# A change to a kernel

A Trainium2 kernel in raw Bass. Each change is traced through the code before it is run; then its result is given, and at the end why.

## The inputs

From the reference program:

~~~python
D_MODEL = 1024
BATCH = 1
SEQ = 256
DEPTH = 1
CHUNK = 64
Q_BLOCK = 128
NORM_EPS = 1e-6
MLA_HEADS = 8
MLA_Q_RANK = 384
MLA_KV_RANK = 256
MLA_NOPE = 64
MLA_ROPE = 32
MLA_QK_DIM = MLA_NOPE + MLA_ROPE
MLA_V = 64
ROPE_THETA = 10000.0
FOX_HEADS = 8
FOX_HEAD_DIM = 64
FOX_WIDTH = FOX_HEADS * FOX_HEAD_DIM
SSM_HEADS = 16
SSM_HEAD_DIM = 64
SSM_INNER = SSM_HEADS * SSM_HEAD_DIM
SSM_GROUPS = 2
SSM_STATE = 128
SSM_CONV = 4
SSM_XBC = SSM_INNER + 2 * SSM_GROUPS * SSM_STATE
D_FF = 2816
FFN_CONV = 3
N_BRANCH = 3
MLA_OUT = MLA_HEADS * MLA_V
MLA_IN = MLA_Q_RANK + MLA_KV_RANK + MLA_ROPE
FOX_IN = 3 * FOX_WIDTH + FOX_HEADS
SSM_IN = SSM_INNER + SSM_XBC + SSM_HEADS
GATE_IN = N_BRANCH * D_MODEL
D_IN = MLA_IN + FOX_IN + SSM_IN + GATE_IN
DEPTH_2 = 2
HEAD_DIM = 64
N_SB_HEADS = 12
SB_WIDTH = N_SB_HEADS * HEAD_DIM
N_MEM_HEADS = 4
MEM_WIDTH = N_MEM_HEADS * HEAD_DIM
MEM_TOKENS = 256
MIX_WIDTH = SB_WIDTH + MEM_WIDTH
POOL_WINDOWS = (2, 4, 8, 16)
SB_BLOCK = 128
def setup_inputs(seed=0):
    out = dict(first_inputs(seed))
    for name, value in second_inputs(seed + 1).items():
        if name != "x":
            out[name + "_2"] = value
    return out
def setup_inputs(seed=0):
    import zlib
    import numpy as np
    out = dict(_drawn_inputs(seed))
    spreads = {}
    factors = {'norm_mix_g': 3.321,
     'b_gate': 8.0,
     'mla_q_norm_g': 8.0,
     'mla_kv_norm_g': 8.0,
     'mla_q_gain': 8.0,
     'mla_k_gain': 8.0,
     'fox_q_gain': 8.0,
     'fox_k_gain': 8.0,
     'ssm_conv_b': 7.439,
     'ssm_D': 45.055,
     'ssm_norm_g': 5.024,
     'norm_ffn_g': 3.937,
     'ffn_conv_b': 8.0,
     'mem_norm_2': 8.0,
     'a_norm_mix_2': 3.907,
     'a_scale_2': 3.93,
     'a_w_mem_kv_2': 2.728,
     'a_norm_ffn_2': 3.438,
     'kv_norm_2': 14.472,
     'b_norm_mix_2': 8.0,
     'b_w_mem_kv_2': 2.925,
     'b_norm_ffn_2': 10.427}
    for name, (base, spread) in spreads.items():
        noise = np.random.default_rng([zlib.crc32(name.encode()), seed]).standard_normal(out[name].shape)
        drawn = base * np.exp(spread * noise) if base else spread * noise
        out[name] = __import__('jax').numpy.asarray(drawn.astype(out[name].dtype))
    for name, factor in factors.items():
        out[name] = (out[name] * factor).astype(out[name].dtype)
    return out
~~~

## The kernel

This version passes the check below. Parts that the changes do not touch are left out, as marked.

~~~python
from collections import Counter
from contextlib import ExitStack
import numpy as np
import concourse.bass as bass
from concourse import mybir
ALU = mybir.AluOpType
ACT = mybir.ActivationFunctionType
AX_X = mybir.AxisListType.X
F32 = mybir.dt.float32
I32 = mybir.dt.int32
F32R = mybir.dt.float32r
P = 128
S = 256
TT = S // P
DM = 1024
KC = DM // P
# ... lines 17 to 23 left out
SSM_XBC = 1536
N_XBC = SSM_XBC // P
SSM_H = 16
# ... lines 27 to 48 left out
def constants():
    at, parts = {}, []
# ... lines 51 to 53 left out
    zero = 0 * one
# ... lines 55 to 87 left out
    first = np.concatenate(parts, 1)
# ... lines 89 to 96 left out
def parameters(i):
    at, parts = {}, []
# ... lines 99 to 114 left out
    both = np.concatenate([cw, cb], 0)
# ... lines 116 to 119 left out
    put("A_log", np.broadcast_to(np.tile(i["ssm_A_log"][0], 2), (P, 2 * SSM_H)))
# ... lines 121 to 167 left out
def load_key(stage, i):
    if stage in ("uk", "uv"):
# ... lines 170 to 172 left out
    if stage == "uq":
        return "uq", i // 2
# ... lines 175 to 182 stand in the diff
    def late(name, groups):
        per = len(groups) // 4
        out = []
        for i in range(4):
            out += groups[per * i:per * i + per] + [("sq", name, i)]
            if i:
                out.insert(len(out) - 1 - (per > 1), ("ns", name, i - 1))
# ... lines 190 to 207 stand in the diff
        n = len(heads)
        out = [("G", *heads[0])]
        for t in range(n + 2):
            out += [("A", *heads[t])] if t < n else []
# ... lines 212 to 217 stand in the diff
        return out
    dense = [("g", "xbc", n) for n in range(6)] + [("g", "z", n) for n in range(4)]
    dense += [(("g", "gate", 4 + n), ("g", "brf", n))[m] for n in range(4) for m in (0, 1)]
    dense += [(("g", "gate", n), ("g", "brm", n))[m] for n in range(4) for m in (0, 1)]
# ... lines 222 to 249 left out
    heads = [("sb", h) for h in range(12)] + [("memb", h) for h in range(4)]
# ... lines 251 to 254 left out
STEPS = order()
# ... lines 256 to 261 left out
    group, load, last, s_use, t_use, o_use, normed, split = {}, {}, {}, {}, {}, {}, {}, {}
# ... lines 263 to 299 left out
SMALL = [s[1] for s in STEPS if s[0] == "nm" and s[1][1:].isdigit() and s[1] != "x1"]
SOFTMAX = ("fox", "mla", "mema", "memb")
GROUP, LOAD, LAST, S_USE, T_USE, O_USE, NORMED, SPLITS = number(STEPS)
# ... lines 303 to 319 left out
        before = BY_LOAD.get(LOAD[key] - RING)
        if before is not None and before not in SPLITS:
# ... lines 322 to 339 left out
def build(nc, cst_at, par_at, x_in, mem_in, pos_in, cst_in, cst2_in, par_in, w, out):
    with ExitStack() as ctx:
        def sb(name, shape, dt=F32):
            return ctx.enter_context(nc.sbuf_tensor(name, shape, dt))
        def sem(name):
            return ctx.enter_context(nc.semaphore(name))
        ring = sb("ring", [P, RING, SLOT])
        w_hi = sb("w_hi", [P, 2, SLOT], F32R)
        w_lo = sb("w_lo", [P, 2, SLOT], F32R)
        cst = sb("cst", [P, cst_in.shape[1]])
        par = sb("par", [P, par_in.shape[1]])
# ... lines 351 to 357 stand in the diff
        mvv = sb("mvv", [P, 2, TT, S])
        fdt = sb("fdt", [P, 4, 48])
        logf = sb("logf", [P, TT, FOX_H])
        adt = sb("adt", [P, TT, SSM_H])
        rT = sb("rT", [P, TT])
        expA = sb("expA", [P, 2 * SSM_H])
        halves = sb("halves", [P, 24 + 5 * N_XBC])
# ... lines 365 to 368 left out
        st = sb("st", [P, 2, 8])
        acc = sb("acc", [P, 2, 2 * S])
        sg = sb("sg", [P, 2, 2 * S])
        def zone():
            z = ExitStack()
            return z, lambda name, shape, dt=F32: z.enter_context(nc.sbuf_tensor(name, shape, dt))
        z, zb = zone()
        merged = zb("merged", [P, KC, S])
        vals = zb("vals", [P, 2, TT, FOX_W])
        fv = vals[:, 0, :, :]
        mv = vals[:, 1, :, :]
        fqk = zb("fqk", [P, 8, S])
        mqk = zb("mqk", [P, 16, S])
# ... lines 382 to 389 stand in the diff
        cqkv = xbc[:, 0:5, :]
        zs = mem
# ... lines 392 to 394 left out
        yssm = mqk[:, 0:8, :]
        gates3 = mqk[:, 8:16, :]
        z.close()
        z, zb = zone()
# ... lines 399 to 404 stand in the diff
        merged_h = zb("merged_h", [P, KC, S], F32R)
        merged_l = zb("merged_l", [P, KC, S], F32R)
        z.close()
        z, zb = zone()
# ... lines 409 to 411 left out
        z, zb = zone()
# ... lines 413 to 421 left out
        z, zb = zone()
# ... lines 423 to 427 left out
        banks = [ctx.enter_context(nc.psum_tensor(f"bank{b}", [P, 512], F32)) for b in range(RING)]
        Sb = [ctx.enter_context(nc.psum_tensor(f"S{b}", [P, 512], F32)) for b in range(2)]
        Tb = ctx.enter_context(nc.psum_tensor("T", [P, 512], F32))
        Ob = ctx.enter_context(nc.psum_tensor("O", [P, 512], F32))
        const_in = sem("const_in")
        x_here = [sem(f"x_here{i}") for i in range(4)]
# ... lines 434 to 437 left out
        s_done, t_done, o_done = sem("s_done"), sem("t_done"), sem("o_done")
# ... lines 439 to 447 left out
        small_ready = sem("small_ready")
        half_ready = sem("half_ready")
# ... lines 450 to 452 left out
        headed = sem("headed")
# ... lines 454 to 462 left out
        rest_in = sem("rest_in")
        head_hi = sem("head_hi")
# ... lines 465 to 470 stand in the diff
        stored = sem("stored")
        padded = sem("padded")
        def C(name, a=0, b=None):
            o, n = cst_at[name]
            which = cst
            if o >= cst.shape[1]:
                which, o = cst2, o - cst.shape[1]
            return which[:, o + a:o + (n if b is None else b)]
# ... lines 479 to 481 left out
        def Pm(name, c=0, p0=0, p1=P):
            o = par_at[name] + c
            return par[p0:p1, o:o + 1]
# ... lines 485 to 487 left out
        def flat(ap):
            return ap.rearrange("p a b -> p (a b)")
# ... lines 490 to 508 left out
        def head_io(k, h):
            hp = 64 * (h % 2)
            c = h // 2
            vs = slice(64 * h, 64 * h + 64)
            if k == "fox":
                return fqk[hp:hp + 64, c, :], fqk[hp:hp + 64, 4 + c, :], fv[:, :, vs], yf[:, c, :]
            if k == "mla":
                return mqk[0:QK, h, :], mqk[0:QK, 8 + h, :], mv[:, :, vs], ym[:, c, :]
            if k == "sb":
                return qk_sb[hp:hp + 64, c, :], qk_sb[hp:hp + 64, 6 + c, :], v_sb[:, :, vs], mix_sb[:, c, :]
            if k == "ssd":
                return None, None, xtok[:, :, vs], yssm[:, c, :]
            layer = 0 if k == "mema" else 1
            to = mixa[:, 6 + c, :] if k == "mema" else mix_sb[:, 6 + c, :]
            return (qma_ if k == "mema" else qm)[hp:hp + 64, c, :], mk[hp:hp + 64, layer, c, :], mvv[:, layer, :, vs], to
        def split_to(name):
            if name == "mixb":
                return [("kv_norm_2", xn2h, xn2l), ("b_norm_mix_2", xh, xl)]
            if name == "x1":
                return [("norm_mix_g", xrh, xrl)]
            return [(norm_io(name)[2], xh, xl)]
        def used(key):
# ... lines 531 to 536 stand in the diff
        def halves_of(wide):
            return (0, wide // 2), (wide // 2, wide)
        def hid_parts(j):
            return (t[:, bass.ds(j, 1), :].rearrange("p o t -> p (o t)") for t in (hid_hi, hid_lo))
        block = ctx.enter_context(nc.Block())
# ... lines 542 to 551 stand in the diff
            done = {("min", 0)}
            def load(key):
                n = LOAD[key]
                src = w["ukv" if key[0] == "ukv" else key[0]][key[1]]
                if n >= RING:
                    before = BY_LOAD[n - RING]
                    sp.wait_ge(*((lo_ready, SPLITS[before] + 1) if before in SPLITS else used(before)))
                sp.dma_start(ring[:, n % RING, 0:src.shape[-1]], src).then_inc(landed[n % RING], 16)
            def ffn_loads(name):
# ... lines 561 to 564 left out
                with sp.Fori(1, NFF // RING) as it:
                    for u in range(RING):
                        sp.wait_ge(lo_ready, it * RING + (q0 + u - RING + 1))
                        sp.dma_start(ring[:, (n0 + u) % RING, :],
                                     src[bass.ds(it * RING + u, 1), :, :].rearrange("o p n -> (o p) n"))\
                          .then_inc(landed[(n0 + u) % RING], 16)
                for j in range(NFF // RING * RING, NFF):
# ... lines 572 to 577 stand in the diff
                    sp.dma_start(flat(mem[:, :, :]), mem_in).then_inc(mem_here, 16)
                elif s[0] == "g":
                    key = load_key(*s[1:])
# ... lines 581 to 584 left out
                elif s[0] == "ffn":
                    ffn_loads(s[1])
                    if s[1] == "1":
                        sp.wait_ge(normed, NORMED["ffn1"] + 4)
                        sp.dma_start(cst2[:, :], cst2_in).then_inc(cst2_here, 16)
            for i in range(4):
                sp.wait_ge(normed, NORMED["last"] + i + 1)
                sp.dma_start(out[:, 2 * i * S:2 * (i + 1) * S], flat(x[:, 2 * i:2 * i + 2, :])).then_inc(stored, 16)
            sp.wait_ge(stored, 64)
        @block.tensor
        def _(pe):
# ... lines 596 to 617 left out
            def three(out, w_of, x_of, ks, wait=None, stationary=True, whole=True, start=True, **kw):
# ... lines 619 to 628 left out
            def staggered(outs, w_of, x_of, first):
                for ks in (range(0, KC - 2), range(KC - 2, KC)):
                    for m, out in enumerate(outs):
# ... lines 632 to 638 stand in the diff
                if first is not None and len(parts) == 2:
                    return staggered([b[0:width, m * S:m * S + S] for m, (_, width) in enumerate(parts)],
                                     lambda m, a, k: W[a][:, k * wide + parts[m][0]:k * wide + sum(parts[m])],
                                     lambda a, k: xs[a][:, k, :], first)
                for m, (c0, width) in enumerate(parts):
                    if half not in (None, m):
# ... lines 645 to 651 stand in the diff
                W = split_parts(load_key(stage, i))
                b = banks[GROUP[stage, i] % RING]
                for tt in range(TT):
                    if half not in (None, tt):
# ... lines 656 to 660 left out
            def feature_major(stage, i, W, kc, wide, parts, src, first=None, kp=P):
                b = banks[GROUP[stage, i] % RING]
                for m, (c0, width, p0) in enumerate(parts):
                    for k in range(kc):
                        if first is not None and m == 0:
                            pe.wait_ge(*first(k))
                        last = mm(b[p0:p0 + width, m * S:m * S + S], W[0:kp, k * wide + c0:k * wide + c0 + width],
                                  src(k), start=(k == 0), stop=(k == kc - 1))
                return last
# ... lines 670 to 683 left out
            two = [(0, P, 0), (P, P, 0)]
            two3 = [(0, P), (P, P)]
            def ahead(i, m, k0):
# ... lines 687 to 690 left out
                if m == 0 and k0 < 6:
                    pe.wait_ge(headed, O_USE["sb", 5 if k0 else 3] + 1)
# ... lines 693 to 712 left out
            def group(stage, i, half=None):
# ... lines 714 to 716 left out
                if ("half", stage, i) in STEPS and half is None:
                    half = 1
# ... lines 719 to 722 left out
                W = ring[:, u % RING, :]
                raw = (xrh, xrl)
                if (stage, i) == ("min", 0):
                    for quarter in range(4):
                        pe.wait_ge(*((lo_ready, 1) if quarter == 3 else (head_low, quarter + 1)))
                        for m in range(2):
                            last = three(banks[g % RING][:, m * S:m * S + S],
                                         lambda a, k: (w_hi, w_lo)[a][:, 0, k * 256 + m * P:k * 256 + (m + 1) * P],
# ... lines 731 to 739 stand in the diff
                    last = feature3(stage, i, P + QK, [(0, P), (P, QK)], None, raw)
                elif stage == "fv":
                    last = token3(stage, i, 256)
                elif stage[:4] == "down":
                    base = FFN_BASE[stage[4]]
                    hidden = lambda k: (up_hid, base + k + 1)
                    for half in range(2):
                        parts = split_parts((stage, 2 * i + half))
# ... lines 748 to 768 left out
                elif stage == "memkv":
                    ms = lambda k: mem[:, k, :]
                    if i % 2 == 0:
                        last = feature_major(stage, i, W, KC, 256, two, ms, after("mem") if i == 0 else None)
# ... lines 773 to 782 stand in the diff
                    last = feature3(stage, i, 256, two3, (lambda k: (merged_lo, k // 2 + 1)) if i == 0 else None,
                                    (merged_h, merged_l))
                elif stage == "qma":
                    last = feature3(stage, i, 256, two3, after("mixa"))
# ... lines 787 to 795 left out
                elif stage == "outa":
                    if i == 0:
                        have("wg", 2)
                        pe.wait_ge(headed, O_USE["mema", 1] + 1)
# ... lines 800 to 806 left out
                elif stage in ("qq", "qmb"):
                    pe.wait_ge(normed, NORMED["mixb"] + KC)
                    last = feature3(stage, i, 256, two3, half=half)
                elif stage == "outb":
                    if i == 0:
                        pe.wait_ge(headed, O_USE["memb", 1] + 1)
# ... lines 813 to 819 left out
            def ffn(name):
                g0, q0 = GROUP["up" + name, 0], SPLITS["up" + name, 0]
                def up(u, it):
# ... lines 823 to 825 left out
                    W = w_hi[:, q % 2, :], w_lo[:, q % 2, :]
                    w_of = lambda m, a, k: W[a][:, k * 256 + m * P:k * 256 + (m + 1) * P]
                    x_of = lambda a, k: (xh, xl)[a][:, k, :]
                    halves = [banks[g % RING][:, m * S:(m + 1) * S] for m in range(2)]
                    if isinstance(it, int) and u == it == 0:
                        staggered(halves, w_of, x_of, after("ffn" + name)).then_inc(grouped, 1)
# ... lines 832 to 863 left out
            def norm_sums(s):
# ... lines 865 to 871 left out
                if name in SMALL:
                    lhs = C("blk") if width == 64 else Cp("ones", 0, QK, 0, QK)
                    half = SMALL.index(name) % 2
# ... lines 875 to 878 left out
            def scores(s):
# ... lines 880 to 891 left out
                if k == "fox":
                    if h == 0:
                        pe.wait_ge(normed, NORMED["f3"] + 1)
# ... lines 895 to 922 left out
            def turn(s):
# ... lines 924 to 940 left out
                blocks = [0, 1, 2] if k in ("fox", "mla") else [0, 2, 1, 3]
                for j, c in enumerate(blocks):
                    last = nc.tensor.transpose(b[:, j * P:(j + 1) * P], pr[:, r, c * P:(c + 1) * P], C("ident"))
                last.then_inc(t_done, 1)
# ... lines 945 to 952 stand in the diff
                    n["weighted"] += 1
                    pe.wait_ge(weighted, n["weighted"])
                if k == "fox" and h == 0:
# ... lines 956 to 960 left out
                if k == "sb" and h % 4 == 0:
                    have("kv", h // 4)
                if k == "ssd" and h == 0:
# ... lines 964 to 970 stand in the diff
                else:
                    last = mm(o[:, P:S], v[:, 1, :], p[:, S:384], start=False, stop=True)
                last.then_inc(o_done, 1)
            pe.wait_ge(const_in, 32)
            for _ in range(12):
                mm(Ob[:, 0:P], C("ones"), C("ones"), start=True, stop=True)
            for s in STEPS:
# ... lines 978 to 1003 left out
                elif s[0] == "xt":
                    b = t_bank(s)
                    pe.wait_ge(finished, 6)
                    for j in range(4):
                        last = nc.tensor.transpose(b[:, j * P:(j + 1) * P],
                                                   xbc[:, 2 * s[1] + j // 2, (j % 2) * P:(j % 2 + 1) * P], C("ident"))
                    last.then_inc(t_done, 1)
# ... lines 1011 to 1017 stand in the diff
                    last.then_inc(t_done, 1)
                elif s[0] == "rt":
# ... lines 1020 to 1031 left out
        def _(act):
# ... lines 1033 to 1044 left out
            def high(raw, q, wait_landed, wait_used=None):
# ... lines 1046 to 1048 left out
                for a, e in halves_of(raw.shape[-1]):
                    A(w_hi[:, q % 2, a:e], raw[:, a:e], ACT.Copy).then_inc(hi_ready, 1)
            def head_high(i):
                act.wait_ge(landed[0] if i == 3 else head_in[i], 16)
                a, e = i * SLOT // 4, (i + 1) * SLOT // 4
                A(w_hi[:, 0, a:e], ring[:, 0, a:e], ACT.Copy).then_inc(hi_ready if i % 2 else head_hi, 1)
# ... lines 1055 to 1061 left out
            def group(stage, i):
# ... lines 1063 to 1070 left out
                if stage in copies:
# ... lines 1072 to 1075 left out
                    if stage == "kv":
                        for tt in range(TT):
                            last = A(v_sb[:, tt, i * S:(i + 1) * S], b[:, tt * S:(tt + 1) * S], ACT.Identity,
                                     bias=C("zero"), scale=rT[:, tt:tt + 1])
# ... lines 1080 to 1087 left out
                    A(to, pair, ACT.Copy).then_inc(free, 1)
                elif stage in ("xbc", "z", "gate"):
# ... lines 1090 to 1099 left out
                    if stage == "xbc":
                        if i == 0:
                            act.wait_ge(half_ready, 1)
                        for m in range(2):
                            c = 2 * i + m
                            last = A(acc[:, r, m * S:(m + 1) * S], b[:, m * S:(m + 1) * S], ACT.Identity,
                                     bias=halves[:, 24 + c:25 + c], scale=half_tap(c, 3))
# ... lines 1107 to 1109 left out
                        A(sg[:, r, :], acc[:, r, :], ACT.Tanh, bias=C("zero")).then_inc(tanhed, 1)
# ... lines 1111 to 1148 left out
            def squares(name, i=None):
# ... lines 1150 to 1172 left out
                if i is None:
                    A(sqr[0:p, 0:ch * S].rearrange("p (c t) -> p c t", c=ch), src[:, 0:ch, :], ACT.Square,
                      bias=Cp("zero", 0, p)).then_inc(squared, 1)
                    return
                if i >= 2:
                    act.wait_ge(sq_added, 3 * n["wide"] + 1)
                A(sqr[:, i % 2 * 2 * S:(i % 2 + 1) * 2 * S], flat(src[:, 2 * i:2 * i + 2, :]), ACT.Square,
                  bias=C("zero")).then_inc(sq_part, 1)
                if name == "last":
                    act.wait_ge(sq_part, 4 * n["wide"] + i + 1)
# ... lines 1183 to 1190 left out
            def norm_rstd(s):
# ... lines 1192 to 1204 left out
                if name == "cq":
                    act.wait_ge(again_t, 4)
                    act.wait_ge(evacuated[GROUP["min2", 0] % RING], GROUP["min2", 0] // RING + 1)
                A(rstd[0:p, 0:cols], lnv[0:p, 0:cols], ACT.Exp, bias=Cp("zero", 0, p), scale=-0.5)\
                    .then_inc(rstd_ready, 1)
            def raw_high(i):
                act.wait_ge(x_here[i], 16)
# ... lines 1212 to 1218 left out
            def head_exp(s):
# ... lines 1220 to 1223 left out
                if k == "ssd":
# ... lines 1225 to 1228 left out
                    A(pr[:, r, 0:384], b[:, 0:384], ACT.Exp, bias=C("zero")).then_inc(s_free[u % 2], 1)
                elif k == "sb":
# ... lines 1231 to 1237 left out
                    A(log, log, ACT.Ln, bias=C("one")).then_inc(exped, 1)
                else:
# ... lines 1240 to 1244 left out
                    for j, (a, e) in enumerate(edges):
                        last = A(pr[:, r, a:e], b[:, a:e] if memory else sc[:, r, a:e], ACT.Exp,
                                 bias=st[:, r, j:j + 1], scale=SC64 if memory else 1.0,
                                 accum_out=st[:, r, 2 + j:3 + j])
                    last.then_inc(s_free[u % 2] if memory else exped, 1)
            def head_turn(s):
# ... lines 1251 to 1254 left out
                if n["heads"] >= 2:
                    act.wait_ge(o_done, n["heads"] - 1)
# ... lines 1257 to 1260 left out
                A(pT[:, r, 0:cols], Tb[:, 0:cols], ACT.Copy).then_inc(t_free, 1)
            def stick_exp(s):
# ... lines 1263 to 1267 left out
                A(pT[:, h % 2, 0:384], pr[:, h % 2, 0:384], ACT.Exp, bias=C("zero")).then_inc(weighted, 1)
            def head_out(s):
                _, k, h = s
                n["heads"] += 1
# ... lines 1272 to 1278 stand in the diff
                def up(j, u, it):
                    g = g0 + u
                    bank, free = banks[g % RING], evacuated[g % RING]
                    r = u % 2
                    def parts():
# ... lines 1284 to 1291 left out
                    if conv:
                        if not (isinstance(j, int) and j < 2):
                            act.wait_ge(hid_t, it * RING + (u - 1))
                        for m in range(2):
                            o = par_at["ffn_conv"] + 4 * m
                            last = A(acc[:, r, m * S:(m + 1) * S], pr[:, r, m * S:(m + 1) * S], ACT.Identity,
                                     bias=par[:, bass.ds(j * 8 + o + 3, 1)], scale=par[:, bass.ds(j * 8 + o + 2, 1)])
# ... lines 1299 to 1301 left out
                    else:
                        A(sg[:, r, 0:S], acc[:, r, 0:S], ACT.Silu, bias=C("zero")).then_inc(up_silu, 1)
                def conv_silu(u, it):
                    act.wait_ge(tapped, it * 2 * RING + (2 * u + 2))
                    A(sg[:, u % 2, 0:S], acc[:, u % 2, 0:S], ACT.Silu, bias=C("zero")).then_inc(up_silu, 1)
# ... lines 1307 to 1310 left out
                        up(it * RING + u, u, it)
                for j in range(NFF // RING * RING, NFF):
# ... lines 1313 to 1325 stand in the diff
                    g = GROUP["min2", 0]
                    act.wait_ge(evacuated[g % RING], g // RING + 1)
                    own(A(mqk[NOPE:QK, 9:16, :], mqk[NOPE:QK, 8, :].unsqueeze(1).to_broadcast([ROPE, 7, S]), ACT.Copy))
# ... lines 1329 to 1352 left out
                elif s[0] == "ft":
                    act.wait_ge(f_y, 1)
                    A(fdt[:, 1, :], fdt[:, 1, :], ACT.Exp, bias=C("zero"), scale=-1.0).then_inc(f_e, 1)
                    act.wait_ge(f_u, 1)
                    A(fdt[:, 3, :], fdt[:, 2, :], ACT.Ln, bias=C("zero")).then_inc(f_l, 1)
                elif s[0] == "rt":
                    act.wait_ge(t_done, T_USE[s] + 1)
                    A(rT[:, :], Tb[:, 0:2 * P:P], ACT.Copy).then_inc(t_free, 1)
# ... lines 1361 to 1370 left out
        def _(dve):
            n = Counter()
            V = nc.vector
            stt = V.scalar_tensor_tensor
# ... lines 1375 to 1385 left out
            def low(raw, q, it, count):
# ... lines 1387 to 1395 left out
            def splits(g, behind=None):
                for key in split_at(g, behind):
# ... lines 1398 to 1400 left out
                    low(ring[:, u % RING, 0:w[key[0]].shape[-1]], q, 0, q + 1)
            def pair(ap, i):
                return flat(ap[:, 2 * i:2 * i + 2, :])
# ... lines 1404 to 1410 stand in the diff
                dve.wait_ge(t_free, use)
                yf_ = y.rearrange("p (t c) -> p t c", t=2)[:, :, 0:FOX_H]
                own(V.tensor_scalar(yf_, yf_, -1.0, None, ALU.mult))
                stt(e, y, -1.0, y, ALU.mult, ALU.max).then_inc(f_y, 1)
                dve.wait_ge(f_e, 1)
                V.tensor_scalar(u, e, 1.0, None, ALU.add).then_inc(f_u, 1)
# ... lines 1417 to 1422 left out
                dve.wait_ge(small_ready, 1)
# ... lines 1424 to 1452 left out
            def merged_low(i):
                dve.wait_ge(merged_hi, i + 1)
                V.tensor_tensor(flat(merged_l[:, 2 * i:2 * i + 2, :]), pair(merged, i),
                                flat(merged_h[:, 2 * i:2 * i + 2, :]), ALU.subtract).then_inc(merged_lo, 1)
            def factor(wide, p=P):
                return rstd[0:p, 0:S].unsqueeze(1).to_broadcast([p, 2, wide])
            def group(stage, i):
# ... lines 1460 to 1490 left out
                if stage == "xbc":
# ... lines 1492 to 1506 left out
                    stt(pair(xbc, i), sg[:, r, :], 1.0, acc[:, r, :], ALU.add, ALU.mult).then_inc(finished, 1)
# ... lines 1508 to 1515 left out
                elif stage in ("brm", "brf", "brs"):
# ... lines 1517 to 1521 left out
                    gate = pair(gates3, i) if stage == "brs" else sg[:, (n["fin"] - 1) % 2, :]
# ... lines 1523 to 1591 left out
            def add_squares(name, i):
# ... lines 1593 to 1601 left out
                V.tensor_tensor(total[:, :], sqr[:, 0:2 * S] if i == 1 else total[:, :],
                                sqr[:, 0:2 * S] if i == 2 else sqr[:, 2 * S:4 * S], ALU.add).then_inc(sq_added, 1)
# ... lines 1604 to 1624 left out
            def again(i):
                def rest(i):
                    dve.wait_ge(again_hi, i + 1)
                    V.tensor_tensor(pair(xl, i), sqr[:, i % 2 * 2 * S:(i % 2 + 1) * 2 * S], pair(xh, i),
                                    ALU.subtract).then_inc(again_lo, 1)
# ... lines 1630 to 1639 left out
            def head_probs(s):
# ... lines 1641 to 1644 left out
                if k == "ssd":
                    dve.wait_ge(s_free[u % 2], u // 2 + 1)
                    if n["heads"] >= 2:
                        dve.wait_ge(o_done, n["heads"])
# ... lines 1649 to 1663 left out
                else:
                    dve.wait_ge(s_done, u + 1)
                    if k in ("mema", "memb"):
                        own(V.tensor_reduce(st[:, r, 0:2], b[:, :].rearrange("p (a t) -> p a t", a=2), AX_X, ALU.max,
                                            negate=True))
                        V.tensor_scalar(st[:, r, 0:2], st[:, r, 0:2], SC64, None, ALU.mult).then_inc(masked, 1)
                        dve.wait_ge(s_free[u % 2], u // 2 + 1)
                        edges = [(0, S), (S, 2 * S)]
                    else:
                        stt(sc[:, r, 0:384], b[:, 0:384], SC64 if k == "fox" else SC_MLA,
                            C("m_fox" if k == "fox" else "m_mla"), ALU.mult, ALU.add).then_inc(s_free[u % 2], 1)
# ... lines 1675 to 1694 left out
            def head_out(s):
                _, k, h = s
                n["heads"] += 1
                if k != "ssd" or h % 2 == 0:
# ... lines 1699 to 1705 stand in the diff
                conv = name == "1"
                g0, n0, q0 = GROUP["up" + name, 0], LOAD["up" + name, 0], SPLITS["up" + name, 0]
                base = FFN_BASE[name]
                def up(j, u, it):
# ... lines 1710 to 1712 left out
                    def parts():
# ... lines 1714 to 1736 left out
                def hidden(j, u, it):
# ... lines 1738 to 1742 left out
                    hi, lo = hid_parts(j)
                    V.tensor_copy(hi, h).then_inc(hid_high, 1)
                    dve.wait_ge(hid_high, it * RING + (base + u + 1))
                    V.tensor_tensor(lo, h, hi, ALU.subtract).then_inc(up_hid, 1)
# ... lines 1747 to 1751 left out
                if conv:
                    dve.wait_ge(up_hid, NFF // RING * RING)
# ... lines 1754 to 1766 stand in the diff
                    softplus()
                elif s[0] == "ffn":
# ... lines 1769 to 1785 left out
                elif s[0] == "rope":
# ... lines 1787 to 1798 left out
                    V.tensor_tensor(part, part, tg[rows, 0, :], ALU.add).then_inc(roped, 1)
                elif s[0] == "cb":
                    u = S_USE[s]
                    dve.wait_ge(s_done, u + 1)
                    V.tensor_tensor(cbm[:, s[1], :], Sb[u % 2][:, 0:384], C("k_incl"), ALU.mult)\
# ... lines 1804 to 1809 stand in the diff
                    head_out(s)
        @block.gpsimd
        def _(pool):
            n = Counter()
            Q = nc.gpsimd
            def decays(s):
                _, k, h = s
# ... lines 1817 to 1823 stand in the diff
                    pool.wait_ge(s_done, S_USE["A", k, h - 2] + 1 if h >= 2 else S_USE["A", "fox", FOX_H - 2 + h] + 1)
                v = logf if k == "fox" else adt
# ... lines 1826 to 1829 left out
            def up(j, u, it):
                r = u % 2
                h = sg[:, r, S:2 * S]
                hi, lo = hid_parts(j)
# ... lines 1834 to 1838 left out
                Q.tensor_tensor(lo, h, hi, ALU.subtract).then_inc(up_hid, 1)
# ... lines 1840 to 1846 left out
def kernel(**inputs):
# ... lines 1848 to 1853 left out
    par_at, par = parameters(i)
# ... lines 1855 to 1868 left out
~~~

## The check

Each version is built for the chip and then run in the instruction-level simulator with its race detector on. The run must end, and the outputs must be finite and agree with the reference within bounds. A version can fail by a data race, a semaphore race, a deadlock, NaN or inf, wrong values, a read of memory that it has not written, or a refusal by the build. The simulator fills memory that was never written with NaN and refuses most reads of bytes that still belong to an earlier tile.

## Change 1, to the kernel above

~~~diff
--- before.py
+++ after.py
@@ -175,8 +175,9 @@
     if stage[:4] == "down":
         return stage, 2 * i + 1
     return stage, i
-SPLIT = ("min", "min2", "fqk", "fv", "xbc", "z", "gate", "brs", "out1", "qma", "pool",
+SPLIT = ("min", "min2", "fqk", "fv", "xbc", "z", "gate", "brm", "brf", "brs", "out1", "qma", "pool",
          "kk", "kv", "qq", "qmb")
+BRANCHES = ("fox", "mla")
 def order():
     def norm(name):
         return [(k, name, i) for i in range(4) for k in ("sq", "ns")] + [("nm", name)]
@@ -190,18 +191,18 @@
         return out
     def down(n):
         return [("g", f"down{n}", c) for c in range(KC)]
-    st = [("raw", 0), ("head", 0), ("raw", 1), ("head", 1), ("sq", "x1", 0), ("raw", 2), ("head", 2), ("sq", "x1", 1)]
-    st += [("raw", 3), ("head", 3), ("sq", "x1", 2), ("sq", "x1", 3), ("first",), ("ns", "x1", 0), ("nm", "x1")]
-    st += [("again", 0), ("again", 1), ("g", "min", 0), ("again", 2), ("again", 3), ("g", "min", 1), ("g", "min2", 0)]
+    st = [(k, i) for i in range(4) for k in ("raw", "head")] + [("first",)] + [("sq", "x1", i) for i in range(4)]
+    st += [("ns", "x1", 0), ("nm", "x1"), ("again", 0), ("again", 1), ("g", "min", 0), ("again", 2), ("again", 3)]
+    st += [("g", "min", 1), ("g", "min2", 0)]
     st += [("rest",), ("sq", "cq"), ("g", "fqk", 0), ("nm", "cq"), ("sq", "ckv"), ("kr",), ("g", "fqk", 1), ("nm", "ckv")]
     st += [("trig", 0), ("sq", "f0"), ("g", "fqk", 2), ("nm", "f0"), ("trig", 1)] + [("sq", "mem", i) for i in range(4)]
     st += [("g", "uq", 0), ("g", "uq", 1), ("sq", "f1"), ("sq", "m0"), ("g", "fqk", 3), ("ns", "mem", 0), ("ns", "mem", 3), ("nm", "mem")]
-    st += [("nm", "f1"), ("ft",), ("trig", 2), ("trig", 3), ("sin",)]
-    st += [("g", "uq", 2), ("nm", "m0"), ("sq", "f2"), ("sq", "m1"), ("g", "uq", 3), ("g", "fv", 0), ("nm", "f2")]
-    st += [("rope", 0), ("nm", "m1"), ("sq", "f3"), ("sq", "m2"), ("g", "fv", 1), ("nm", "f3")]
-    st += [("rope", 1), ("nm", "m2"), ("sq", "m3"), ("g", "memkv", 0), ("rope", 2)]
-    st += [("g", "uk", 0), ("nm", "m3"), ("g", "uk", 1), ("sq", "m4"), ("g", "uk", 2), ("g", "uk", 3), ("rope", 3)]
-    st += [("nm", "m4"), ("sq", "m5"), ("g", "uv", 0), ("g", "uv", 1)]
+    st += [("nm", "f1"), ("ft",), ("trig", 2)]
+    st += [("g", "uq", 2), ("nm", "m0"), ("sq", "f2"), ("sq", "m1"), ("g", "uq", 3), ("g", "fv", 0), ("trig", 3)]
+    st += [("nm", "f2"), ("nm", "m1"), ("sq", "f3"), ("sq", "m2"), ("sin",), ("g", "fv", 1), ("nm", "f3")]
+    st += [("rope", 0), ("sq", "m3"), ("g", "memkv", 0), ("nm", "m2"), ("rope", 1)]
+    st += [("g", "uk", 0), ("nm", "m3"), ("g", "uk", 1), ("sq", "m4"), ("g", "uk", 2), ("g", "uk", 3), ("rope", 2)]
+    st += [("nm", "m4"), ("sq", "m5"), ("g", "uv", 0), ("g", "uv", 1), ("rope", 3)]
     for t in range(5, 8):
         st += [("g", "memkv", t - 4), ("rope", t - 1), ("nm", f"m{t}")] + ([("sq", f"m{t + 1}")] if t < 7 else [])
     def ticks(heads, fill):
@@ -212,6 +213,7 @@
             out += [("D", *heads[t - 2])] if t >= 2 else []
             out += [("C", *heads[t - 1])] if 1 <= t <= n else []
             out += [("B", *heads[t])] if t < n else []
+            out += [("L", *heads[t - 2])] if t >= 2 and heads[t - 2][0] in BRANCHES and heads[t - 2][1] % 2 else []
             out += [("E", *heads[t - 1])] if 1 <= t <= n else []
             out += [("G", *heads[t + 1])] if t + 1 < n else []
             out += fill(t)
@@ -351,7 +353,9 @@
         x = sb("x", [P, KC, S])
         xh = sb("xh", [P, KC, S], F32R)
         xl = sb("xl", [P, KC, S], F32R)
-        sqr = sb("sqr", [P, 4 * S])
+        with ExitStack() as z:
+            sqr = z.enter_context(nc.sbuf_tensor("sqr", [P, 4 * S], F32))
+        yfl = sb("yfl", [P, 4, S], F32R)
         lnv = sb("lnv", [P, 2 * S])
         rstd = sb("rstd", [P, 2 * S])
         mk = sb("mk", [P, 2, 2, S])
@@ -382,8 +386,7 @@
         xbc = zb("xbc", [P, N_XBC, S])
         mem = zb("mem", [P, KC, S])
         cbm = zb("cbm", [P, 2, 384])
-        yf = zb("yf", [P, 4, S])
-        ym = fv.rearrange("p t (a s) -> p (t a) s", a=2)
+        yf = zb("yf", [P, 4, S], F32R)
         pos = sg[:, 0, :].bitcast(I32)
         trig = merged[:, 0:4, :].rearrange("p (a c) t -> p a (c t)", a=2)
         tg = merged[:, 4:8, :].rearrange("p (a c) t -> p a (c t)", a=2)
@@ -399,6 +402,12 @@
         zb("hole0", [P, 3 * KC, S])
         xrh = zb("xrh", [P, KC, S], F32R)
         xrl = zb("xrl", [P, KC, S], F32R)
+        z.close()
+        z, zb = zone()
+        zb("hole2", [P, KC, S])
+        ym = zb("ym", [P, 4, S], F32R)
+        zb("hole3", [P, 20, S])
+        yml = zb("yml", [P, 4, S], F32R)
         z.close()
         z, zb = zone()
         zb("hole1", [P, KC, S])
@@ -465,6 +474,7 @@
         head_in, head_low = [sem(f"head_in{i}") for i in range(3)], sem("head_low")
         sq_part, sq_added = sem("sq_part"), sem("sq_added")
         t_ready, xh_ready = sem("t_ready"), sem("xh_ready")
+        y_high = sem("y_high")
         hid_t, hid_high = sem("hid_t"), sem("hid_high")
         cst2_here = sem("cst2_here")
         tapped = sem("tapped")
@@ -531,6 +541,9 @@
             return (half_done, HALVES[key] + 1) if key in HALVES else (grouped, LAST[key] + 1)
         def sums_bank(name):
             return Tb if name == "ssm" else Sb[S_USE["nm", name] % 2]
+        def o_half(k, h):
+            a = O_USE[k, h // 2] % 2 * S
+            return Ob[:, a:a + S]
         def stick_parts(h):
             both = (sc, G)[h % 2]
             return both[:, 0, 0:384], both[:, 1, 0:384]
@@ -542,10 +555,8 @@
         @block.sync
         def _(sp):
             sp.dma_start(cst[:, 0:EARLY], cst_in[:, 0:EARLY]).then_inc(const_in, 16)
-            sp.dma_start(par[:, :], par_in).then_inc(const_in, 16)
+            sp.dma_start(par[:, 0:KC], par_in[:, 0:KC]).then_inc(const_in, 16)
             for i in range(4):
-                sp.dma_start(flat(x[:, 2 * i:2 * i + 2, :]), x_in[:, i * 2 * S:(i + 1) * 2 * S])\
-                  .then_inc(x_here[i], 16)
                 a = i * SLOT // 4
                 sp.dma_start(ring[:, 0, a:a + SLOT // 4], w["min"][0][:, a:a + SLOT // 4])\
                   .then_inc(landed[0] if i == 3 else head_in[i], 16)
@@ -572,6 +583,7 @@
                     load((stage, j))
             for s in STEPS:
                 if s == ("rest",):
+                    sp.dma_start(par[:, KC:], par_in[:, KC:]).then_inc(rest_in, 16)
                     sp.dma_start(cst[:, EARLY:], cst_in[:, EARLY:]).then_inc(rest_in, 16)
                     sp.dma_start(pos[NOPE:QK, :], pos_in).then_inc(pos_here, 16)
                 elif s == ("sq", "cq"):
@@ -632,7 +644,7 @@
                         last = three(out, lambda a, k: w_of(m, a, k), x_of, ks, first if m == 0 else None,
                                      whole=ks[-1] == KC - 1, start=m == 0, skip_group_check=True)
                 return last
-            def feature3(stage, i, wide, parts, first=None, xs=None, half=None):
+            def feature3(stage, i, wide, parts, first=None, xs=None, half=None, ks=range(KC)):
                 xs = xs or (xh, xl)
                 W = split_parts(load_key(stage, i))
                 b = banks[GROUP[stage, i] % RING]
@@ -645,7 +657,7 @@
                         continue
                     last = three(b[0:width, m * S:m * S + S],
                                  lambda a, k: W[a][:, k * wide + c0:k * wide + c0 + width],
-                                 lambda a, k: xs[a][:, k, :], range(KC), first if m == 0 else None)
+                                 lambda a, k: xs[a][:, k, :], ks, first if m == 0 else None)
                 return last
             def token3(stage, i, wide, first=None, xs=None, half=None):
                 xs = xs or (xh, xl)
@@ -731,9 +743,10 @@
                                          lambda a, k: raw[a][:, k, :], range(2 * quarter, 2 * quarter + 2),
                                          (lambda k: (normed, k // 2 + 1)) if m == 0 else None,
                                          whole=quarter == 3, start=m == 0, skip_group_check=True)
+                elif stage == "min":
+                    feature3(stage, i, 256, two3, None, raw, 0)
                     total_sums(("ns", "x1", 3))
-                elif stage == "min":
-                    last = feature3(stage, i, 256, two3, None, raw)
+                    last = feature3(stage, i, 256, two3, None, raw, 1)
                 elif stage in ("fqk", "xbc", "z", "gate"):
                     last = feature3(stage, i, 256, two3, after("again") if (stage, i) == ("fqk", 0) else None, None, half)
                 elif stage == "min2":
@@ -773,10 +786,10 @@
                     else:
                         last = token_major(stage, i, W, KC, 256, ms)
                 elif stage in ("brm", "brf"):
-                    y, o = (ym, O_USE["mla", 3]) if stage == "brm" else (yf, O_USE["fox", 3])
+                    ys, o = ((ym, yml), O_USE["mla", 3]) if stage == "brm" else ((yf, yfl), O_USE["fox", 3])
                     if i == 0:
                         pe.wait_ge(headed, o + 1)
-                    last = feature_major(stage, i, W, 4, 256, two, lambda k: y[:, k, :])
+                    last = feature3(stage, i, 256, two3, None, ys, ks=range(4))
                 elif stage == "brs":
                     last = feature3(stage, i, 256, two3, after("ssm") if i == 0 else None)
                 elif stage == "out1":
@@ -945,8 +958,8 @@
             def values(s):
                 _, k, h = s
                 _, _, v, _ = head_io(k, h)
-                if h % 2 == 0 and O_USE[k, h // 2] >= 1:
-                    pe.wait_ge(headed, O_USE[k, h // 2])
+                if h % 2 == 0 and O_USE[k, h // 2] >= 2:
+                    pe.wait_ge(headed, O_USE[k, h // 2] - 1)
                 if k in SOFTMAX:
                     pe.wait_ge(t_free, T_USE["C", k, h] + 1)
                 else:
@@ -964,7 +977,7 @@
                     pe.wait_ge(t_free, T_USE["xt", 3] + 1)
                 p = pT[:, h % 2, :]
                 hp = 64 * (h % 2)
-                o = Ob[hp:hp + 64, :]
+                o = o_half(k, h)[hp:hp + 64, :]
                 mm(o[:, 0:S], v[:, 0, :], p[:, 0:S], start=True, stop=False)
                 if k in ("mema", "memb"):
                     last = mm(o[:, 0:S], v[:, 1, :], p[:, S:2 * S], start=False, stop=True)
@@ -1011,7 +1024,7 @@
                 elif s[0] == "ft":
                     b = t_bank(s)
                     have("min2", 0)
-                    pe.wait_ge(rest_in, 16)
+                    pe.wait_ge(rest_in, 32)
                     for tt in range(TT):
                         last = nc.tensor.transpose(b[:, tt * 24:(tt + 1) * 24], acc[0:24, 0, tt * P:(tt + 1) * P],
                                                    Cp("ident", 0, 24, 0, 24))
@@ -1272,7 +1285,7 @@
                 if k == "ssd" or h % 2 == 0:
                     return
                 act.wait_ge(o_done, n["heads"])
-                A(head_io(k, h)[3], Ob[:, 0:S], ACT.Copy).then_inc(headed, 1)
+                A(head_io(k, h)[3], o_half(k, h), ACT.Copy).then_inc(y_high if k in BRANCHES else headed, 1)
             def ffn(name):
                 conv = name == "1"
                 g0, n0, q0 = GROUP["up" + name, 0], LOAD["up" + name, 0], SPLITS["up" + name, 0]
@@ -1313,13 +1326,18 @@
                     up(j, j % RING, j // RING)
                 if conv:
                     conv_silu((NFF - 1) % RING, (NFF - 1) // RING)
+            for i in range(4):
+                nc.scalar.dma_start(flat(x[:, 2 * i:2 * i + 2, :]), x_in[:, i * 2 * S:(i + 1) * 2 * S])\
+                    .then_inc(x_here[i], 16)
             exp_and_ln()
             act.wait_ge(const_in, 32)
-            A(expA[:, :], par[:, par_at["A_log"]:par_at["A_log"] + 2 * SSM_H], ACT.Exp, bias=C("zero"))\
-                .then_inc(small_ready, 1)
             for s in STEPS:
                 if s[0] == "g":
                     group(*s[1:])
+                elif s[0] == "rest":
+                    act.wait_ge(rest_in, 32)
+                    A(expA[:, :], par[:, par_at["A_log"]:par_at["A_log"] + 2 * SSM_H], ACT.Exp, bias=C("zero"))\
+                        .then_inc(small_ready, 1)
                 elif s[0] == "raw":
                     raw_high(s[1])
                 elif s[0] == "kr":
@@ -1404,7 +1422,6 @@
             def softplus():
                 use = T_USE["ft",] + 1
                 dve.wait_ge(t_done, use)
-                dve.wait_ge(rest_in, 16)
                 y, e, u, l = (fdt[:, j, :] for j in range(4))
                 o = par_at["fdt_bias"]
                 V.tensor_tensor(y, Tb[:, 0:48], par[:, o:o + 48], ALU.add).then_inc(t_free, 1)
@@ -1699,7 +1716,7 @@
                     return
                 c = h // 2
                 dve.wait_ge(o_done, n["heads"])
-                stt(yssm[:, c, :], xbc[:, c, :], Pm("ssm_D", c), Ob[:, 0:S], ALU.mult, ALU.add).then_inc(headed, 1)
+                stt(yssm[:, c, :], xbc[:, c, :], Pm("ssm_D", c), o_half(k, h), ALU.mult, ALU.add).then_inc(headed, 1)
                 dve.wait_ge(headed, O_USE[k, c] + 1)
                 V.tensor_tensor(yssm[:, c, :], yssm[:, c, :], zs[:, c, :], ALU.mult).then_inc(summed, 1)
             def ffn(name):
@@ -1754,13 +1771,15 @@
                     for j in range(NFF // RING * RING, NFF):
                         hidden(j, j % RING, j // RING)
             dve.wait_ge(const_in, 32)
-            for o, name, wide in ((0, "b_gate", 24), (24, "ssm_conv_b", N_XBC), (24 + N_XBC, "ssm_conv_w", 4 * N_XBC)):
-                last = V.tensor_scalar(halves[:, o:o + wide], par[:, par_at[name]:par_at[name] + wide], 0.5, None,
-                                       ALU.mult)
-            last.then_inc(half_ready, 1)
             for s in STEPS:
                 if s[0] == "g":
                     group(*s[1:])
+                elif s[0] == "rest":
+                    dve.wait_ge(rest_in, 32)
+                    for o, name, wide in ((0, "b_gate", 24), (24, "ssm_conv_b", N_XBC), (24 + N_XBC, "ssm_conv_w", 4 * N_XBC)):
+                        last = V.tensor_scalar(halves[:, o:o + wide], par[:, par_at[name]:par_at[name] + wide], 0.5, None,
+                                               ALU.mult)
+                    last.then_inc(half_ready, 1)
                 elif s[0] == "trig":
                     angles_(s[1])
                 elif s[0] == "ft":
@@ -1804,6 +1823,11 @@
                         .then_inc(s_free[u % 2], 1)
                 elif s[0] == "B":
                     head_probs(s)
+                elif s[0] == "L":
+                    n["low"] += 1
+                    dve.wait_ge(y_high, n["low"])
+                    lo = (yfl if s[1] == "fox" else yml)[:, s[2] // 2, :]
+                    V.tensor_tensor(lo, o_half(*s[1:]), head_io(*s[1:])[3], ALU.subtract).then_inc(headed, 1)
                 elif s[0] == "C":
                     head_stick(s)
                 elif s[0] == "D":
@@ -1817,7 +1841,7 @@
                 if k not in ("fox", "ssd"):
                     return
                 if n["G"] == 0:
-                    pool.wait_ge(rest_in, 16)
+                    pool.wait_ge(rest_in, 32)
                     pool.wait_ge(f_ready, 1)
                 n["G"] += 1
                 if h >= 2 or k == "ssd":
~~~

### Trace

1. The hunks in the order of the diff:
- `SPLIT` gains `brm` and `brf`; `BRANCHES` is new.
- `order()` moves the `sq x1` steps after all raw/head steps and `first` ahead of them, and moves `sin`, the ropes and several norms.
- `ticks` gains `L` for odd fox/mla heads, between `B` and `E`.
- `sqr` is allocated and released, and `yfl` follows it.
- `yf` becomes F32R; `ym` and `yml` go in a new zone.
- New semaphore `y_high`; new `o_half` picks columns 0:256 or 256:512 of `Ob`.
- SP loads `par[:, 0:KC]` early and the rest on `rest_in`; x loads move to ACT.
- `feature3` gets `ks`; `min` 1 is done in two halves round `total_sums`.
- `brm`/`brf` use `feature3`.
- `values` waits one use less and writes `o_half`.
- `rest_in` thresholds go from 16 to 32.
- ACT `head_out` signals `y_high` for branches.
- `expA` and `halves` move to `rest`.
- DVE gains the `L` subtract, which increments `headed`.

2. Are the early parameters complete? `const_in` still receives 16 + 16, and its waits are 32. Only columns 0:8 of `par` are present then. The order inside `parameters` is left out, so whether these are `norm_mix_g` cannot be read. The visible early consumers that need more, `expA` and `halves`, move behind `rest_in` 32. Softplus loses its own `rest_in` wait, but the same DVE queue waits for 32 at `rest`, which precedes `ft` in `STEPS`. The PE and Pool waits become 32, the full sum of the two DMAs. A value of 32 needs both DMAs complete. No mixed count remains in the printed lines.

3. Does moving the x loads starve anything? They are issued on ACT before its first wait, and each has its own `x_here[i]`. `raw_high` waits 16. It closes.

4. Is `min` 1 safe in two halves? `feature3(..., 0)` runs m = 0, then `total_sums`, then m = 1 with the same split weights. The `sq x1` steps stand before `min` 1 on ACT and DVE, so the sums PE needs do not depend on that group. No cycle is visible.

5. Does `yfl` damage `sqr`? Both are 4·256·4 = 4096 bytes, and the second takes the released place. The first `L` is in tick 3 of the fox heads. The visible `m7` norm stands before the heads, and its DVE result waits on sums that read `sqr`. The later wide norms come after the branch products. The fill lines are left out, but no printed reader of `sqr` lies between. Space does not grow here.

6. What do `ym` and `yml` cover? In units of S, merged is 0:8, vals 8:16, fqk 16:24, mqk 24:40. `ym` is 8:12, the same place as the old alias of `fv`. `yml` is 8 + 4 + 20 = 32:36, which is mqk rows 8 to 11, the keys of mla heads 0 to 3. `L` for heads 1, 3, 5, 7 writes rows 8, 9, 10, 11, the keys of heads 0, 1, 2, 3. Each such score precedes the output that `o_done` and `y_high` announce. The keys are spent. `gates3` rows are filled by groups whose place is left out.

7. Are the branch products legal and complete? `ks=range(4)` reads four 256-column blocks of split weights and rows 0 to 3 of `ys`. High and low parts are F32R, as in the other `feature3` calls. The i = 0 wait is `headed` at the last use + 1, and `headed` is now raised only after the low part, which follows `y_high`. Both operands are written first.

8. Can different engines meet one `headed` wait? Fox, mla and ssd increments all come from DVE; mema, sb and memb come from ACT. The mema work needs the later `mixa` norm, which depends on the finished first layer. The change of producer is therefore ordered. `y_high` has one producer and counts 1 to 8.

9. Does `o_half` keep `Ob` safe? Fox c = 0 has O_USE 0, columns 0:256. Fox c = 1 has O_USE 1, columns 256:512. `Ob` is `[P, 512]` F32, 2048 bytes, one bank. For h = 2, `if h % 2 == 0 and O_USE[k, h // 2] >= 2` is false, so PE takes no `headed` wait. For h = 4, use 2, the wait is `headed` >= 1, which covers use 0 only. Bytes do not overlap between neighbouring uses, but the bank is shared.

10. Is the ACT read of use 0 ordered before the PE write of use 1? In tick 3 the order is A(3), D(1), C(2), B(3), L(1), E(2). ACT performs D(1), then the C(2) copy that raises `t_free`; PE's D(2), in tick 4, waits for that `t_free`. ACT is strict FIFO, so the ACT read is behind PE's wait. That pair closes.

11. Is the DVE read of use 0 ordered with it? `V.tensor_tensor(lo, o_half(*s[1:]), head_io(*s[1:])[3], ALU.subtract)` reads all 128 partitions of columns 0:256 after `y_high` 1. D(2) on PE needs `t_free` for C(2), hence DVE's B(2) of tick 2. L(1) stands after B(3) in tick 3, and nothing in D(2)'s printed waits follows L(1). In the other direction, L(1) waits only for `y_high` 1, not for D(2). So PE can write partitions 0:64, columns 256:512, while DVE reads partitions 0:128, columns 0:256.

12. Does a middle trip differ? For use 2 (h = 4) PE waits `headed` >= 1, while L(3) of use 1 raises `headed` to 2. The same gap stands. The last branch trip, mla h = 6 at use 7, waits `headed` >= 6, while L(5) gives 7. Before the change the wait was the full O_USE, which kept each read ahead of the next write. The Trainium skill's page "PSUM — Partial Sum Buffer" says a TensorE write and a VectorE read in one bank and quadrant collide even at disjoint columns, and that guarding must be by bank and quadrant.

13. Weighed: the aliases, thresholds and counts close as far as printed. The unordered pair in steps 11 and 12 recurs at each branch pair and is met first at fox heads 1 and 2. The remaining doubt is whether the detector counts by bank or by byte. The forecast is a PSUM bank conflict on `O` between DVE's `L` read and PE's next `values`.

Verdict before the run: it fails with a data race (chance of passing: 32 in 100).

### Result

The version failed with a data race.

~~~text
PsumBankConflict: PSUM bank conflict (core 0): DVE READ(O) and the earlier PE WRITE(O) both use PSUM bank 7, partitions 0-31, and nothing orders them: the earlier instruction is PE instruction #819 and engine DVE is only synchronized with PE instructions through #764.
Prior Instruction I-1469 :  PE Matmult out=[dt.float32@O_set+384:[[512, 64], [1, 128]]] in=[dt.float32@pT_set+256:[[1024, 128], [1, 128]], dt.float32@vals_set+640:[[2048, 128], [1, 64]]] start_tensor_calc=False stop_tensor_calc=True tile_size=(128, 64) tile_position=(0, 0)  update:S[o_done]++1
Current Instruction I-9999 : DVE TensorTensor wait:S[y_high]>=1 out=[dt.float32r@yfl_set:[[1024, 128], [1, 256]]] in=[dt.float32@O_set:[[512, 128], [1, 256]], dt.float32r@yf_set:[[1024, 128], [1, 256]]] op=AluOpType.subtract  update:S[headed]++1
~~~

## Trying a fix

Steps 11 and 12 found it: PE #819 writes `O_set+384`, the second `values` matmul of fox head 2, while DVE's `L` read at `y_high` 1 is synchronized only through #764. The repair must finish each read of bank 7 first; `O_USE - 1` is the faulty count.

~~~diff
--- before.py
+++ after.py
@@ -959,6 +959,6 @@
                 _, k, h = s
                 _, _, v, _ = head_io(k, h)
-                if h % 2 == 0 and O_USE[k, h // 2] >= 2:
-                    pe.wait_ge(headed, O_USE[k, h // 2] - 1)
+                if h % 2 == 0 and O_USE[k, h // 2] >= 1:
+                    pe.wait_ge(headed, O_USE[k, h // 2])
                 if k in SOFTMAX:
                     pe.wait_ge(t_free, T_USE["C", k, h] + 1)
~~~

Use u now waits for u increments of `headed`, so the read of use u - 1 is over. `L(t-2)` precedes `D(t-1)` of the next tick in `STEPS` and needs only `y_high` from earlier work, so no cycle is visible. The split products and `o_half` stay. The remaining risk is a hidden fault in the `sqr`/`yfl` or `yml`/`gates3` aliases, whose other users are partly left out, or in the moved early parameters. That weighs less than the closed pair. Chance of passing: 77 in 100.

The patched version passed the check.

The two runs bear out step 11: the message names its pair, and with the full `headed` count the patched version passed the check. It was not run on a chip. The patch cures the fault. It gives up the loosened wait, and with it the overlap of a pair's first product with the read of the pair before; `o_half` still alternates columns but no longer buys that. The split products stay. The aliases and moved parameters that the forecast doubted raised no report in this check.

## Why change 1 failed

Before the change the full count of `headed` kept the ACT read of each branch use ahead of the next use's first write. The change loosened that count and added a later DVE read in `L`, which nothing else orders against that write. The rule is in the message and in the Trainium skill's page on PSUM: a TensorE write and a VectorE read in one bank and quadrant collide even at disjoint columns. Overlapping in time on a chip, they raise an error and mostly corrupt the read.

The trace in hindsight. The forecast before the first run was right. Steps 9, 11 and 12 decided it, and they hold. Step 13's doubt between bank and byte is settled: for accesses of two different engines to PSUM the detector goes by bank and partitions, not by column.

Step 12's "mla h = 6 at use 7" is inferred: the numbering of `O_USE` and the order of the heads are left out, though `ym` over `fv` and `yssm` over the mla queries call for fox, then mla, then ssd. Steps 2, 5, 6 and 8 lean partly on left-out lines (the layout of `parameters`, readers of `sqr`, the fills of `gates3`, the order of the mema work). The trace named no second fault, and the patched version showed none in this check.

To carry over. When a PSUM buffer is double-buffered inside one bank and a wait is loosened by one use, check every access of the previous use, including one newly added on another engine, against the next use's accesses from other engines, by bank and quadrant rather than by column.
